# A change to a kernel

A Trainium2 kernel in Tile. Each change is traced through the code before it is run; then its result is given, and at the end why.

## The inputs

From the reference program:

~~~python
D_MODEL = 1024
BATCH = 1
SEQ = 2048
DEPTH = 1
CTX_LEN = 256
GRID_W = 64
W_CONV = D_MODEL
W_LRU = D_MODEL
LRU_BLOCKS = 8
LRU_BW = W_LRU // LRU_BLOCKS
CONV_A_WIDTH = 3
CONV_B_WIDTH = 4
LRU_C = 8.0
RMS_EPS = 1e-6
PROJ_WIDTHS = (W_CONV, W_CONV, W_CONV, W_CONV, W_LRU, W_LRU, D_MODEL, D_MODEL)
SPLIT_POINTS = tuple(int(v) for v in np.cumsum(PROJ_WIDTHS)[:-1])
D_IN = int(sum(PROJ_WIDTHS))
kernel_name = "hybrid_shortconv_rglru_dit_block"
_drawn_inputs = setup_inputs
def setup_inputs(seed: int = 0) -> dict:
    key = jax.random.key(seed)
    ks = jax.random.split(key, 20)
    f32 = jnp.float32
    nrm = lambda k, shape, s: jax.random.normal(k, shape, f32) * s
    x = nrm(ks[0], (BATCH, SEQ, D_MODEL), 1.0)
    c = nrm(ks[1], (BATCH, D_MODEL), 1.0)
    ctx = nrm(ks[2], (BATCH, CTX_LEN, D_MODEL), 1.0)
    c_ctx = nrm(ks[3], (D_MODEL,), 1.0)
    w_ada = nrm(ks[4], (DEPTH, D_MODEL, 3 * D_MODEL), D_MODEL ** -0.5)
    b_ada = nrm(ks[5], (DEPTH, 3 * D_MODEL), 0.02)
    norm_g = 1.0 + nrm(ks[6], (DEPTH, D_MODEL), 0.05)
    w_in = nrm(ks[7], (DEPTH, D_MODEL, D_IN), D_MODEL ** -0.5)
    conv3_w = nrm(ks[8], (DEPTH, CONV_A_WIDTH, W_CONV), CONV_A_WIDTH ** -0.5)
    conv4_w = nrm(ks[9], (DEPTH, CONV_B_WIDTH, W_LRU), CONV_B_WIDTH ** -0.5)
    conv4_b = nrm(ks[10], (DEPTH, W_LRU), 0.02)
    lru_wr = nrm(ks[11], (DEPTH, 2, LRU_BLOCKS, LRU_BW, LRU_BW), LRU_BW ** -0.5)
    lru_br = nrm(ks[12], (DEPTH, 2, W_LRU), 0.02)
    lru_wi = nrm(ks[13], (DEPTH, 2, LRU_BLOCKS, LRU_BW, LRU_BW), LRU_BW ** -0.5)
    lru_bi = nrm(ks[14], (DEPTH, 2, W_LRU), 0.02)
    a_pow = jax.random.uniform(ks[15], (DEPTH, 2, W_LRU), f32, 0.9, 0.999)
    base = a_pow ** (1.0 / LRU_C)
    lru_lambda = jnp.log(base) - jnp.log1p(-base)
    w_out_a = nrm(ks[16], (DEPTH, W_CONV, D_MODEL), W_CONV ** -0.5)
    w_out_b = nrm(ks[17], (DEPTH, W_LRU, D_MODEL), W_LRU ** -0.5)
    w_o = nrm(ks[18], (DEPTH, D_MODEL, D_MODEL), D_MODEL ** -0.5)
    final_g = 1.0 + nrm(ks[19], (D_MODEL,), 0.05)
    return {"x": x, "c": c, "ctx": ctx, "c_ctx": c_ctx, "w_ada": w_ada, "b_ada": b_ada,
            "norm_g": norm_g, "w_in": w_in, "conv3_w": conv3_w, "conv4_w": conv4_w,
            "conv4_b": conv4_b, "lru_wr": lru_wr, "lru_br": lru_br, "lru_wi": lru_wi,
            "lru_bi": lru_bi, "lru_lambda": lru_lambda, "w_out_a": w_out_a,
            "w_out_b": w_out_b, "w_o": w_o, "final_g": final_g}
def setup_inputs(seed=0):
    import zlib
    import numpy as np
    out = dict(_drawn_inputs(seed))
    spreads = {}
    factors = {'ctx': 10.762, 'lru_br': 26.868, 'lru_bi': 8.0}
    for name, (base, spread) in spreads.items():
        noise = np.random.default_rng([zlib.crc32(name.encode()), seed]).standard_normal(out[name].shape)
        drawn = base * np.exp(spread * noise) if base else spread * noise
        out[name] = __import__('jax').numpy.asarray(drawn.astype(out[name].dtype))
    for name, factor in factors.items():
        out[name] = (out[name] * factor).astype(out[name].dtype)
    return out
~~~

## The kernel

This version passes the check below. Lines that stand in the diff are not repeated here, as marked.

~~~python
from contextlib import ExitStack
import concourse.bass as bass
import concourse.tile as tile
from concourse import mybir
from concourse._compat import with_exitstack
F32 = mybir.dt.float32
F32R = mybir.dt.float32r
AF = mybir.ActivationFunctionType
ALU = mybir.AluOpType
PSUM = bass.MemoryType.PSUM
P = 128
D = 1024
K = D // P
SEQ = 2048
CTX = 256
T = 512
NT = SEQ // T
ROW = 64
EPS = 1e-6
PARAMS = (("g", K), ("bada", 3 * K), ("w3", 3 * K), ("w4", 4 * K), ("b4", K), ("br", 2 * K),
# ... lines 21 to 27 stand in the diff
    def load(dst, src):
        nc.sync.dma_start(out=dst, in_=src)
    def stt(o, a, s, b, op0, op1, **kw):
        dve.scalar_tensor_tensor(o, a, s, b, op0=op0, op1=op1, **kw)
    M, AD, SU = ALU.mult, ALU.add, ALU.subtract
    ps = ctx.enter_context(tc.tile_pool(name="ps", bufs=6, space=PSUM))
    bd = ctx.enter_context(tc.tile_pool(name="bd", bufs=2, space=PSUM))
    cst = ctx.enter_context(tc.tile_pool(name="cst", bufs=1))
    big = ctx.enter_context(tc.tile_pool(name="big", bufs=4))
    wp = ctx.enter_context(tc.tile_pool(name="wp", bufs=2))
    def acc(name):
        return ps.tile([P, T], F32, tag="acc", name=name)
    h_dram = tc.dram_tile([2, P, K, T], F32, name="h_dram")
    pk_dram = tc.dram_tile([K, 2, P, 3, T], F32, name="pk_dram")
    yl_dram = tc.dram_tile([K, NT, P, T], F32, name="yl_dram")
    pa_dram = tc.dram_tile([K, NT, P, T], F32, name="pa_dram")
# ... lines 44 to 49 stand in the diff
        o += n
    def col(nme, j):
        return pv[nme][:, j:j + 1]
    ones = cst.tile([P, P], F32, name="ones")
    dve.memset(ones, 1.0)
    epsd = cst.tile([P, 1], F32, name="epsd")
    dve.memset(epsd, EPS)
    sc = cst.tile([P, K, 2], F32, name="sc")
    A(sc[:, :, 0], pv["c"], AF.Sigmoid)
    A(sc[:, :, 1], pv["cc"], AF.Sigmoid)
    dve.tensor_mul(sc[:, :, 0], sc[:, :, 0], pv["c"])
    dve.tensor_mul(sc[:, :, 1], sc[:, :, 1], pv["cc"])
    ns = cst.tile([P, 2 * K], F32, name="ns")
    hs = cst.tile([P, 2 * K], F32, name="hs")
# ... lines 64 to 87 stand in the diff
            order += [win[4 * K + c], win[2 * K + c], win[c], win[K + c], win[3 * K + c]]
        order += [win[6 * K + d] for d in range(K)]
        order += [woa[d] for d in range(K)]
    for hf in range(2):
        order += [win[5 * K + c] for c in range(K)]
# ... lines 93 to 100 stand in the diff
        for a, b in ((wh, xh), (wl, xh), (wh, xl)):
# ... lines 102 to 125 stand in the diff
    def bcast_sum(src):
        a = acc("ss")
        n = src.shape[-1]
        pe.matmul(a[:, :n], ones, src, start=True, stop=True)
        return a[:, :n]
    def pq(tag, name, dt=F32R):
# ... lines 132 to 158 stand in the diff
        q = s0.tile([P, 2 * K], F32, name="q")
        stt(t0, lam, -1.0, lam, M, ALU.max)
        A(t0, t0, AF.Exp, scale=-1.0)
        dve.tensor_scalar(q, t0, 2.0, None, op0=AD)
        dve.reciprocal(q, q)
        dve.tensor_mul(q, q, t0)
        dve.tensor_mul(t0, q, q)
        dve.memset(t1, 1.0 / 19)
        for j in range(17, 0, -2):
            dve.tensor_mul(t1, t1, t0)
            dve.tensor_scalar(t1, t1, 1.0 / j, None, op0=AD)
        dve.tensor_mul(t1, t1, q)
        dve.tensor_scalar(q, lam, -1.0, 0.0, op0=M, op1=ALU.max)
# ... lines 172 to 323 stand in the diff
                        dve.tensor_copy(st[:, c, 0:1], pk[:, 2, T - 1:T])
                        if half == 1:
                            for tt in (1, 0):
                                pk = S[tt]
                                init = st[:, c, 1:2] if tt else S[1][:, 1, 0:1]
                                scan(pk[:, 1, ::-1], pk[:, 0, ::-1], pk[:, 1, ::-1], init)
# ... lines 330 to 512 stand in the diff
    import concourse.tile as _tile
    from concourse import mybir as _mybir
    from concourse.bass_utils import run_bass_kernel_spmd as _run
    g = {k: _np.asarray(v) for k, v in inputs.items()}
    def cols(v):
        return v.reshape(-1, P).T
    def blocks(w):
        return w.reshape(K, P, -1, P).transpose(2, 1, 0, 3)
    par = _np.concatenate([cols(v) for v in (
# ... lines 522 to 531 stand in the diff
        "wgate": wa[:, 2 * D:].T.reshape(K, P, D),
        "crow": g["c"].reshape(1, D),
        "win": blocks(g["w_in"][0]),
        "woa": blocks(g["w_out_a"][0]),
        "wob": blocks(g["w_out_b"][0]),
        "wo": blocks(g["w_o"][0]),
        "lru": lw.transpose(2, 3, 0, 1, 4).reshape(K, P, 4, P),
    }
    feed = {k: _np.ascontiguousarray(v) for k, v in feed.items()}
    nc = _bacc.Bacc("TRN2", target_bir_lowering=False, num_devices=1)
    args = [nc.dram_tensor(k, v.shape, _mybir.dt.from_np(v.dtype), kind="ExternalInput").ap()
            for k, v in feed.items()]
    o = nc.dram_tensor("outT", (K, P, SEQ), F32, kind="ExternalOutput").ap()
    with _tile.TileContext(nc) as tc:
        trunk(tc, *args, o)
    r = _run(nc, [feed], core_ids=[0])
    y = r.results[0]["outT"]
    return _np.ascontiguousarray(y.reshape(D, SEQ).T).reshape(1, SEQ, D)
~~~

## The check

Each version is built for the chip and then run in the instruction-level simulator with its race detector on. The run must end, and the outputs must be finite and agree with the reference within bounds. A version can fail by a data race, a semaphore race, a deadlock, NaN or inf, wrong values, a read of memory that it has not written, or a refusal by the build. The simulator fills memory that was never written with NaN and refuses most reads of bytes that still belong to an earlier tile. Tile gives a tile its slot at its first write; tiles of one tag take their slots in the order in which the code first writes them, while other ready work may be reordered; a deadlock over slots is found when the kernel is built. The race detector takes semaphore waits and drains, with what follows from them, as order. Queue order serves between TensorE's matmuls and transposes, except in the row-tile case below; on another engine it does not order a compute instruction's write after an earlier compute instruction's read, whatever the distance. It also counts as data races, when nothing orders them, two engines on one PSUM bank and 32-partition quadrant, reads included; two matmuls from different row tiles of one tiling mode into one bank and quadrant; and two Pool instructions in which different Q7 cores both read or both write the same 16 partitions, the cores being counted from each operand's start partition. A wait on an engine's compute instruction covers its earlier compute instructions. Most reads of SBUF or PSUM bytes last written under another tensor's name are refused, padding included.

## Change 1, to the kernel above

~~~diff
--- before.py
+++ after.py
@@ -21,7 +21,7 @@
           ("bi", 2 * K), ("lam", 2 * K), ("fg", K), ("c", K), ("cc", K))
 NPAR = sum(n for _, n in PARAMS)
 @with_exitstack
-def trunk(ctx: ExitStack, tc: tile.TileContext, par, xT, ctxT, wada, wgate, crow, win, woa, wob, wo, lru, out):
+def trunk(ctx: ExitStack, tc: tile.TileContext, par, eye2, xT, ctxT, wada, wgate, crow, win, woa, wob, wo, lru, out):
     nc = tc.nc
     act, dve, pe = nc.scalar, nc.vector, nc.tensor
     A = act.activation
@@ -44,6 +44,8 @@
     ctx.enter_context(tc.manual_schedule())
     pr = cst.tile([P, NPAR], F32, name="pr")
     load(pr, par)
+    eye = cst.tile([2, 2], F32, name="eye")
+    load(eye, eye2)
     pv, o = {}, 0
     for nme, n in PARAMS:
         pv[nme] = pr[:, o:o + n]
@@ -64,24 +66,6 @@
     st = cst.tile([P, K, 2], F32, name="st")
     ab = cst.tile([P, 2, 2, K], F32, name="ab")
     gate = cst.tile([P, K], F32, name="gate")
-    class Stream:
-        def __init__(self, srcs):
-            self.srcs, self.raw, self.hl = srcs, {}, {}
-        def fetch(self, i):
-            if i < len(self.srcs) and i not in self.raw:
-                r = wp.tile([P, K, P], F32, tag="wr", name=f"wr{i}")
-                load(r, self.srcs[i])
-                self.raw[i] = r
-        def split(self, i):
-            if i >= len(self.srcs):
-                return
-            self.fetch(i)
-            hi = wp.tile([P, K, P], F32R, tag="wh", name=f"wh{i}")
-            lo = wp.tile([P, K, P], F32R, tag="wl", name=f"wl{i}")
-            A(hi, self.raw[i], AF.Copy)
-            dve.tensor_sub(lo, self.raw[i], hi)
-            self.hl[i] = (hi, lo)
-            self.fetch(i + 1)
     order = []
     for hf in range(2):
         for c in range(K):
@@ -93,8 +77,24 @@
         order += [win[7 * K + d] for d in range(K)]
         order += [wob[d] for d in range(K)]
         order += [wo[d] for d in range(K)]
-    ws = Stream(order)
-    pos = [0]
+    raws, parts, special = {}, {}, {}
+    def fetch(i):
+        if i < len(order) and i not in raws:
+            raws[i] = wp.tile([P, K, P], F32, tag="wr", name=f"wr{i}")
+            load(raws[i], order[i])
+    def split(i):
+        if i >= len(order):
+            return
+        fetch(i)
+        if i in special:
+            hi, lo = special[i]()
+        else:
+            hi = wp.tile([P, K, P], F32R, tag="wh", name=f"wh{i}")
+            lo = wp.tile([P, K, P], F32R, tag="wl", name=f"wl{i}")
+        A(hi, raws[i], AF.Copy)
+        dve.tensor_sub(lo, raws[i], hi)
+        parts[i] = (hi, lo)
+        fetch(i + 1)
     def gemm(dst, w, x):
         (wh, wl), (xh, xl) = w, x
         n = 0
@@ -102,24 +102,13 @@
             for k in range(K):
                 pe.matmul(dst, a[:, k, :], b[:, k, :], start=n == 0, stop=n == 3 * K - 1)
                 n += 1
-    def block(x, after, mid=None, pre=None):
-        i = pos[0]
-        pos[0] += 1
-        w = ws.hl.pop(i)
-        if pre:
-            pre(ws.raw[i])
-        for t in range(2):
-            a = acc(f"a{i}_{t}")
-            gemm(a, w, x[t])
-            if t == 0:
-                ws.split(i + 1)
-            if mid:
-                mid(t)
-            after(t, a)
-        ws.raw.pop(i)
+    def unit(i, t, x):
+        a = acc(f"a{i}_{t}")
+        gemm(a, parts[i], x[t])
+        return a
     def rsq(dst, ss, tmp):
-        A(dst, ss, AF.Sqrt, bias=epsd, scale=1.0 / D)
-        dve.reciprocal(dst, dst)
+        A(dst, ss, AF.Ln, bias=epsd, scale=1.0 / D)
+        A(dst, dst, AF.Exp, scale=-0.5)
         stt(tmp, dst, -0.5 / D, dst, M, M)
         stt(tmp, ss, D * EPS, tmp, AD, M)
         stt(dst, tmp, 1.5, dst, AD, M)
@@ -132,27 +121,35 @@
         return big.tile([P, K, T], dt, tag=tag, name=name)
     def pair(tag, name):
         return [(pq(tag, f"{name}{t}h"), pq(tag, f"{name}{t}l")) for t in range(2)]
-    def mod(x, k, v=0):
-        dve.tensor_scalar(x, x, ab[:, v, 0, k:k + 1], ab[:, v, 1, k:k + 1], op0=M, op1=AD)
+    lag = []
+    def flush():
+        while lag:
+            lag.pop(0)()
     def put(dst, k, x):
-        A(dst[0][:, k, :], x, AF.Copy)
-        dve.tensor_sub(dst[1][:, k, :], x, dst[0][:, k, :])
+        hi, lo = dst[0][:, k, :], dst[1][:, k, :]
+        A(hi, x, AF.Copy)
+        lag.append(lambda: dve.tensor_sub(lo, x, hi))
+    def put_h(dst, k, x):
+        hi, lo = dst[0][:, k, :], dst[1][:, k, :]
+        b = ab[:, 0, 1, k:k + 1]
+        A(hi, x, AF.Identity, bias=b)
+        lag.append(lambda: stt(lo, x, b, hi, AD, SU))
+    def mod(x, rs, k, v=0):
+        stt(x, x, ab[:, v, 0, k:k + 1], rs, M, M)
     hT = pair("P", "hA")
     cxs = ExitStack()
     cx = cxs.enter_context(tc.tile_pool(name="cx", bufs=1))
     with tc.tile_pool(name="s0", bufs=1) as s0:
         xs = [pq("Q", f"xs{t}", F32) for t in range(2)]
-        load(xs[0], xT[0])
+        hc = cx.tile([P, K, CTX], F32, name="hc")
         wcs = {}
         def wload(m):
-            wcs[m] = s0.tile([P, K, 2, 2 * P], F32, tag="wc", name=f"wc{m}", bufs=2)
+            wcs[m] = s0.tile([P, K, 4 * P], F32, tag="wc", name=f"wc{m}", bufs=2)
             load(wcs[m], wada[m])
         wload(0)
         wload(1)
-        hc = cx.tile([P, K, CTX], F32, name="hc")
+        load(xs[0], xT[0])
         load(hc, ctxT)
-        load(xs[1], xT[1])
-        ws.fetch(0)
         lam = pv["lam"]
         t0 = s0.tile([P, 2 * K], F32, name="t0")
         t1 = s0.tile([P, 2 * K], F32, name="t1")
@@ -172,152 +169,179 @@
         stt(t1, t1, 2.0, q, M, AD)
         dve.tensor_scalar(ns, t1, -8.0, None, op0=M)
         dve.tensor_scalar(hs, t1, 4.0, None, op0=M)
-        sq = s0.tile([P, T], F32, name="sq")
-        tm = s0.tile([P, T], F32, name="tm")
-        def norm(x, n, name):
-            s = s0.tile([P, T], F32, tag="ssum", name=f"ssum{name}", bufs=2)[:, :n]
+        rss = {}
+        def sums(x, n, key):
+            s = rss[key] = s0.tile([P, n], F32, name=f"rs{key}")
             A(s, x[:, 0, :], AF.Square)
             for k in range(1, K):
-                A(sq[:, :n], x[:, k, :], AF.Square)
-                dve.tensor_add(s, s, sq[:, :n])
-            rsq(s, bcast_sum(s), tm[:, :n])
+                sq = s0.tile([P, T], F32, tag="sq", name="sq", bufs=2)[:, :n]
+                A(sq, x[:, k, :], AF.Square)
+                dve.tensor_add(s, s, sq)
+        def rs_of(key, n):
+            rsq(rss[key], bcast_sum(rss[key]), s0.tile([P, T], F32, tag="sq", name="tm", bufs=2)[:, :n])
+        mods = acc("mods")
+        mv = mods[:, :32].rearrange("p (m a j v) -> p m a j v", m=4, a=2, j=2)
+        rows = {}
+        def matvec(m):
+            r = acc(f"row{m}")[:2, :]
             for k in range(K):
-                dve.tensor_mul(x[:, k, :], x[:, k, :], s)
-        norm(xs[0], T, 0)
-        mods = acc("mods")
-        mv = mods[:, :4 * 2 * 2 * 2].rearrange("p (m a j v) -> p m a j v", m=4, a=2, j=2)
-        for m in range(4):
-            if m >= 2:
-                wload(m)
+                pe.matmul(r, sc[:, k, :], wcs[m][:, k, :], start=k == 0, stop=k == K - 1)
+            rows[m] = s0.tile([2, 4 * P], F32, tag="rows", name=f"rows{m}", bufs=2)
+            A(rows[m], r, AF.Copy)
+        def turn(m):
             for a in range(2):
                 for j in range(2):
-                    for k in range(K):
-                        pe.matmul(mv[:, m, a, j, :], wcs[m][:, k, a, j * P:(j + 1) * P], sc[:, k, :],
-                                  start=k == 0, stop=k == K - 1)
-        norm(hc, CTX, 2)
-        norm(xs[1], T, 1)
-        for v in range(2):
-            for j in range(2):
-                s_, b_ = ab[:, v, 0, j::2], ab[:, v, 1, j::2]
-                dve.tensor_add(s_, mv[:, :, 0, j, v], pv["bada"][:, K + j:2 * K:2])
-                stt(s_, s_, 1.0, pv["g"][:, j::2], AD, M)
-                dve.tensor_add(b_, mv[:, :, 1, j, v], pv["bada"][:, j:K:2])
-        ws.split(0)
+                    q_ = (2 * a + j) * P
+                    pe.matmul(mv[:, m, a, j, :], rows[m][:, q_:q_ + P], eye, start=True, stop=True)
+            k = 2 * m
+            for v in range(2):
+                s_, b_ = ab[:, v, 0, k:k + 2], ab[:, v, 1, k:k + 2]
+                dve.tensor_add(s_, mv[:, m, 0, :, v], pv["bada"][:, K + k:K + k + 2])
+                dve.tensor_add(b_, mv[:, m, 1, :, v], pv["bada"][:, k:k + 2])
+                stt(s_, s_, 1.0, pv["g"][:, k:k + 2], AD, M)
+        def hbuild(t, m):
+            for k in (2 * m, 2 * m + 1):
+                mod(xs[t][:, k, :], rss[t], k)
+                put_h(hT[t], k, xs[t][:, k, :])
+        matvec(0)
+        matvec(1)
+        wload(2)
+        wload(3)
+        fetch(0)
+        load(xs[1], xT[1])
+        fetch(1)
+        sums(xs[0], T, 0)
+        rs_of(0, T)
+        turn(0)
+        hbuild(0, 0)
+        sums(hc, CTX, 2)
+        rs_of(2, CTX)
+        matvec(2)
+        turn(1)
+        hbuild(0, 1)
+        matvec(3)
+        turn(2)
+        hbuild(0, 2)
+        split(0)
+        turn(3)
+        hbuild(0, 3)
+        flush()
+        load(h_dram[0], xs[0])
+        sums(xs[1], T, 1)
+        first = [unit(0, 0, hT)]
+        split(1)
+        first.append(unit(1, 0, hT))
+        rs_of(1, T)
+        for m in range(4):
+            hbuild(1, m)
+        flush()
+        load(h_dram[1], xs[1])
         for k in range(K):
-            mod(hc[:, k, :], k, 1)
-        for t in range(2):
-            for k in range(K):
-                mod(xs[t][:, k, :], k)
-                put(hT[t], k, xs[t][:, k, :])
-            load(h_dram[t], xs[t])
+            mod(hc[:, k, :], rss[2], k, 1)
+            dve.tensor_scalar(hc[:, k, :], hc[:, k, :], ab[:, 1, 1, k:k + 1], None, op0=AD)
     for half in range(2):
+        base = half * 7 * K
         ya = pair("Q", f"ya{half}")
         with tc.tile_pool(name=f"lp{half}", bufs=1) as lp:
             def lt(tag, bufs=1, shape=(P, T), dt=F32):
                 return lp.tile(list(shape), dt, tag=tag, name=tag, bufs=bufs)
-            for c in range(K):
-                wr = lt("br", 1, (P, 4, P))
-                load(wr, lru[c])
-                bh = lt("bh", 1, (P, 4, P), F32R)
-                bl = lt("bl", 1, (P, 4, P), F32R)
-                A(bh, wr, AF.Copy)
-                dve.tensor_sub(bl, wr, bh)
+            def scan(o, a, u, init):
+                dve.tensor_tensor_scan(o, a, u, init, op0=M, op1=AD)
+            wrs = {}
+            def bd_fetch(c):
+                if c < K:
+                    wrs[c] = lt("br", 1, (P, 4, P))
+                    load(wrs[c], lru[c])
+            bd_fetch(0)
+            def step(c):
                 S = {}
-                def conv4(a, xc, n, r):
+                i0 = base + 5 * c
+                def bd_split():
+                    S["bw"] = lt("bh", 1, (P, 4, P), F32R), lt("bl", 1, (P, 4, P), F32R)
+                    A(S["bw"][0], wrs[c], AF.Copy)
+                    dve.tensor_sub(S["bw"][1], wrs[c], S["bw"][0])
+                    bd_fetch(c + 1)
+                def conv4(a, xc, r):
                     A(xc, a, AF.Identity, scale=col("w4", 2 * K + c), bias=col("b4", c))
                     av = a.rearrange("p (g r) -> p g r", r=r)
                     xv = xc.rearrange("p (g r) -> p g r", r=r)
                     stt(xv[:, :, 2:], av[:, :, :r - 2], col("w4", c), xv[:, :, 2:], M, AD)
                     stt(xv[:, :, 1:], av[:, :, :r - 1], col("w4", K + c), xv[:, :, 1:], M, AD)
                     stt(xv[:, :, :r - 1], av[:, :, 1:], col("w4", 3 * K + c), xv[:, :, :r - 1], M, AD)
-                def split_x(xc, n):
-                    xh, xl = lt("xh", 1, dt=F32R), lt("xl", 1, dt=F32R)
-                    A(xh[:, :n], xc, AF.Copy)
-                    dve.tensor_sub(xl[:, :n], xc, xh[:, :n])
-                    return xh[:, :n], xl[:, :n]
-                def bdmm(dst, g, x):
-                    for n, (w, v) in enumerate(((bh, x[0]), (bl, x[0]), (bh, x[1]))):
-                        pe.matmul(dst, w[:, g, :], v, start=n == 0, stop=n == 2)
-                def gates(t, d, g, n=T):
-                    r, i, a = S[t, d]
-                    for j, (dst, b) in enumerate(((r, "br"), (i, "bi"))):
-                        A(dst, g[j], AF.Sigmoid, bias=col(b, d * K + c))
-                def decay(t, dirs=(0, 1)):
-                    for d in dirs:
-                        r, i, a = S[t, d]
-                        A(a, r, AF.Exp, scale=ns[:, d * K + c:d * K + c + 1])
-                        A(r, r, AF.Tanh, scale=hs[:, d * K + c:d * K + c + 1])
-                    for d in dirs:
-                        A(S[t, d][0], S[t, d][0], AF.Sqrt)
-                def drive(t, xc):
-                    for d in range(2):
-                        r, i, a = S[t, d]
-                        dve.tensor_mul(i, i, xc)
-                        stt(r, a, 1.0, r, AD, M)
-                        dve.tensor_mul(i, i, r)
+                def split_x(xc):
+                    n = xc.shape[-1]
+                    xh, xl = lt("xh", 1, dt=F32R)[:, :n], lt("xl", 1, dt=F32R)[:, :n]
+                    A(xh, xc, AF.Copy)
+                    dve.tensor_sub(xl, xc, xh)
+                    S["x"] = (xh, xl)
                 def alloc_gates(t, n=T):
                     pk = lt("pk", 2, (P, 3, T))
                     S[t, 0] = [lt(x)[:, :n] for x in ("rf", "if", "af")]
                     S[t, 1] = [lt("rb")[:, :n], pk[:, 1, :n], pk[:, 0, :n]]
                     S[t] = pk
-                def scan(o, a, u, init):
-                    dve.tensor_tensor_scan(o, a, u, init, op0=M, op1=AD)
-                def bdpair(t, d, x, n=T):
-                    g = []
+                def bdmm(t, d, n=T):
+                    (bh, bl), (xh, xl) = S["bw"], S["x"]
+                    S["g"] = g = []
+                    p_ = bd.tile([P, T], F32, tag="bd", name="bdp") if n < T else None
                     for j in range(2):
-                        p_ = bd.tile([P, T], F32, tag="bd", name="bdp")[:, :n]
-                        bdmm(p_, 2 * d + j, x)
-                        g.append(p_)
-                    gates(t, d, g, n)
-                if half == 0:
-                    def pre(raw):
-                        a = acc("ac")[:, :CTX]
-                        for k in range(K):
-                            pe.matmul(a, raw[:, k, :], hc[:, k, :], start=k == 0, stop=k == K - 1)
-                        xc = lt("xc", 2)[:, :CTX]
-                        conv4(a, xc, CTX, CTX)
-                        S["cx"] = (xc, split_x(xc, CTX))
-                else:
-                    pre = None
-                def mid_l(t):
-                    if half == 0 and t == 0:
-                        xc, x = S["cx"]
-                        alloc_gates("c", CTX)
-                        for d in range(2):
-                            bdpair("c", d, x, CTX)
-                        decay("c")
-                        drive("c", xc)
-                        pk = S["c"]
-                        r, i, a = S["c", 0]
-                        scan(pk[:, 2, :CTX], a, i, 0.0)
-                        dve.tensor_copy(st[:, c, 0:1], pk[:, 2, CTX - 1:CTX])
-                        r, i, a = S["c", 1]
-                        scan(i[:, ::-1], a[:, ::-1], i[:, ::-1], 0.0)
-                        dve.tensor_copy(st[:, c, 1:2], i[:, 0:1])
-                def aft_l(t, a):
-                    xc = lt("xc", 2)
-                    conv4(a, xc, T, ROW)
-                    S["xc", t] = xc
-                    if t == 0:
-                        S["x"] = split_x(xc, T)
-                block(hT, aft_l, mid_l, pre)
-                def mid_g(t):
-                    if t == 0:
-                        alloc_gates(0)
-                    bdpair(0, t, S["x"])
-                    if t == 1:
-                        S["x"] = split_x(S["xc", 1], T)
-                        decay(0)
-                def aft_g(t, a):
+                        if n < T:
+                            q_ = p_[:, j * n:(j + 1) * n]
+                        else:
+                            q_ = bd.tile([P, T], F32, tag="bd", name="bdp")
+                        for m, (w, v) in enumerate(((bh, xh), (bl, xh), (bh, xl))):
+                            pe.matmul(q_, w[:, 2 * d + j, :], v, start=m == 0, stop=m == 2)
+                        g.append(q_)
+                def sig(t, d):
+                    for q_, dst, b in zip(S["g"], S[t, d], ("br", "bi")):
+                        A(dst, q_, AF.Sigmoid, bias=col(b, d * K + c))
+                def decay(t):
+                    for d in range(2):
+                        r, i, a = S[t, d]
+                        A(a, r, AF.Exp, scale=ns[:, d * K + c:d * K + c + 1])
+                        A(r, r, AF.Tanh, scale=hs[:, d * K + c:d * K + c + 1])
+                    for d in range(2):
+                        A(S[t, d][0], S[t, d][0], AF.Sqrt)
+                def drive(t, xc, d):
+                    r, i, a = S[t, d]
+                    dve.tensor_mul(i, i, xc)
+                    stt(r, a, 1.0, r, AD, M)
+                    dve.tensor_mul(i, i, r)
+                def cx_gemm():
+                    a = acc("ac")[:, :CTX]
+                    for k in range(K):
+                        pe.matmul(a, raws[i0][:, k, :], hc[:, k, :], start=k == 0, stop=k == K - 1)
+                    S["xcc"] = lt("xc", 2)[:, :CTX]
+                    conv4(a, S["xcc"], CTX)
+                    split_x(S["xcc"])
+                def cx_bd():
+                    alloc_gates("c", CTX)
+                    for d in range(2):
+                        bdmm("c", d, CTX)
+                        sig("c", d)
+                def cx_scan():
+                    decay("c")
+                    pk = S["c"]
+                    drive("c", S["xcc"], 0)
+                    r, i, a = S["c", 0]
+                    scan(pk[:, 2, :CTX], a, i, 0.0)
+                    dve.tensor_copy(st[:, c, 0:1], pk[:, 2, CTX - 1:CTX])
+                    drive("c", S["xcc"], 1)
+                    r, i, a = S["c", 1]
+                    scan(i[:, ::-1], a[:, ::-1], i[:, ::-1], 0.0)
+                    dve.tensor_copy(st[:, c, 1:2], i[:, 0:1])
+                def conv_x(t, a):
+                    S["xc", t] = lt("xc", 2)
+                    conv4(a, S["xc", t], ROW)
+                def gc(t, a):
                     S["gc", t] = lt("gc", 2)
                     A(S["gc", t], a, AF.Copy)
-                block(hT, aft_g, mid_g)
-                def finish(t):
+                def scans(t):
                     pk = S[t]
-                    drive(t, S["xc", t])
+                    drive(t, S["xc", t], 0)
                     r, i, a = S[t, 0]
                     init = st[:, c, 0:1] if t == 0 else S[0][:, 2, T - 1:T]
                     scan(pk[:, 2, :], a, i, init)
+                    drive(t, S["xc", t], 1)
                     if half == 0:
                         load(pk_dram[c, t], pk)
                     if t == 1:
@@ -330,183 +354,337 @@
                                 dve.tensor_add(pk[:, 2, :], pk[:, 2, :], pk[:, 1, :])
                                 load(yl_dram[c, 2 + tt], pk[:, 2, :])
                             dve.tensor_copy(st[:, c, 1:2], S[0][:, 1, 0:1])
-                def conv3(t):
+                def conv3(t, a):
                     cv = S["gc", t]
-                    y = lt("cn", 2)
+                    dve.tensor_mul(cv, a, cv)
+                    y = S["y", t] = lt("cn", 2)
                     dve.tensor_scalar(y, cv, col("w3", K + c), None, op0=M)
                     cv_, yv = (z.rearrange("p (g r) -> p g r", r=ROW) for z in (cv, y))
                     stt(yv[:, :, 1:], cv_[:, :, :ROW - 1], col("w3", c), yv[:, :, 1:], M, AD)
                     stt(yv[:, :, :ROW - 1], cv_[:, :, 1:], col("w3", 2 * K + c), yv[:, :, :ROW - 1], M, AD)
-                    S["y", t] = y
-                def mid_v(t):
-                    if t == 0:
-                        alloc_gates(1)
-                    bdpair(1, t, S["x"])
-                def aft_v(t, a):
-                    dve.tensor_mul(S["gc", t], a, S["gc", t])
-                    conv3(t)
-                    if t == 0:
-                        finish(0)
-                    else:
-                        decay(1)
-                block(hT, aft_v, mid_v)
-                def aft_b(t, a):
+                def gb(t, a):
                     dve.tensor_mul(S["y", t], S["y", t], a)
-                    if t == 0:
-                        finish(1)
-                block(hT, aft_b)
-                def aft_z(t, a):
+                def za(t, a):
                     sg = lt("sg", 2)
                     A(sg, a, AF.Sigmoid)
                     dve.tensor_mul(sg, sg, a)
                     dve.tensor_mul(S["y", t], S["y", t], sg)
+                    flush()
                     put(ya[t], c, S["y", t])
-                block(hT, aft_z)
+                if half == 0 and c == 0:
+                    bd_split()
+                    conv_x(0, first[0])
+                    gc(0, first[1])
+                    cx_gemm()
+                    a = unit(i0, 1, hT)
+                    split(i0 + 2)
+                    cx_bd()
+                    cx_scan()
+                    conv_x(1, a)
+                    a = unit(i0 + 1, 1, hT)
+                    split(i0 + 3)
+                    gc(1, a)
+                    split_x(S["xc", 0])
+                    alloc_gates(0)
+                    a = unit(i0 + 2, 0, hT)
+                    bdmm(0, 0)
+                    sig(0, 0)
+                    bdmm(0, 1)
+                    sig(0, 1)
+                    decay(0)
+                    split_x(S["xc", 1])
+                    conv3(0, a)
+                    scans(0)
+                else:
+                    if half == 0:
+                        cx_gemm()
+                    a = unit(i0, 0, hT)
+                    bd_split()
+                    if half == 0:
+                        cx_bd()
+                    conv_x(0, a)
+                    if half == 0:
+                        cx_scan()
+                    split_x(S["xc", 0])
+                    flush()
+                    a = unit(i0, 1, hT)
+                    split(i0 + 2)
+                    conv_x(1, a)
+                    a = unit(i0 + 1, 0, hT)
+                    gc(0, a)
+                    alloc_gates(0)
+                    bdmm(0, 0)
+                    sig(0, 0)
+                    a = unit(i0 + 1, 1, hT)
+                    bdmm(0, 1)
+                    split(i0 + 3)
+                    gc(1, a)
+                    sig(0, 1)
+                    split_x(S["xc", 1])
+                    decay(0)
+                    a = unit(i0 + 2, 0, hT)
+                    conv3(0, a)
+                    scans(0)
+                a = unit(i0 + 2, 1, hT)
+                alloc_gates(1)
+                bdmm(1, 0)
+                split(i0 + 4)
+                sig(1, 0)
+                conv3(1, a)
+                a = unit(i0 + 3, 0, hT)
+                bdmm(1, 1)
+                sig(1, 1)
+                decay(1)
+                gb(0, a)
+                a = unit(i0 + 3, 1, hT)
+                split(i0 + 5)
+                gb(1, a)
+                scans(1)
+                a = unit(i0 + 4, 0, hT)
+                za(0, a)
+                a = unit(i0 + 4, 1, hT)
+                split(i0 + 6)
+                za(1, a)
+            for c in range(K):
+                step(c)
+            flush()
         if half == 0:
             cxs.close()
         with tc.tile_pool(name=f"op{half}", bufs=1) as op:
-            sgs = {}
-            rst = {}
-            def aft_m(d):
-                def f(t, a):
-                    if half == 0:
-                        n = 2 * d + t
-                        tt, k = 2 + n // K, n % K
-                        xp = op.tile([P, T], F32, tag="xp", name="xp", bufs=3)
-                        load(xp, xT[tt, :, k, :])
-                        if k == 0:
-                            rst[tt] = op.tile([P, T], F32, tag=f"ss{tt}", name=f"ss{tt}")
-                            A(rst[tt], xp, AF.Square)
+            sgs, rst, xps = {}, {}, {}
+            def xfetch(n):
+                if half == 0 and n < 16:
+                    xps[n] = op.tile([P, 2, T], F32, tag="xp", name=f"xp{n}", bufs=3)
+                    load(xps[n], xT[2 + n % 8 // 4, :, 2 * (n % 4):2 * (n % 4) + 2, :])
+            xfetch(0)
+            xfetch(1)
+            i0 = base + 5 * K
+            for n in range(2 * K):
+                d, t = n // 2, n % 2
+                a = unit(i0 + d, t, hT)
+                if t:
+                    split(i0 + d + 2)
+                s = sgs[d, t] = op.tile([P, T], F32, tag="sm", name="sm", bufs=16)
+                A(s, a, AF.Sigmoid)
+                if half == 0 and n < 8:
+                    tt, x = 2 + n // 4, xps.pop(n)
+                    if n % 4 == 0:
+                        rst[tt] = op.tile([P, T], F32, tag=f"ss{tt}", name=f"ss{tt}")
+                    for j in range(2):
+                        if n % 4 == 0 and j == 0:
+                            A(rst[tt], x[:, 0, :], AF.Square)
                         else:
-                            A(xp, xp, AF.Square)
-                            dve.tensor_add(rst[tt], rst[tt], xp)
-                    s = op.tile([P, T], F32, tag="sm", name="sm", bufs=16)
-                    A(s, a, AF.Sigmoid)
-                    sgs[d, t] = s
-                return f
-            for d in range(K):
-                block(hT, aft_m(d))
+                            A(x[:, j, :], x[:, j, :], AF.Square)
+                            dve.tensor_add(rst[tt], rst[tt], x[:, j, :])
+                    xfetch(n + 2)
+                if half == 0 and n in (8, 10):
+                    tt = 2 + (n - 8) // 2
+                    rsq(rst[tt], bcast_sum(rst[tt]), op.tile([P, T], F32, tag="tm", name="tm2"))
             if half == 0:
                 hN = pair("P", "hB")
-                tm2 = op.tile([P, T], F32, tag="xp", name="tm2", bufs=3)
-                for tt in (2, 3):
-                    rsq(rst[tt], bcast_sum(rst[tt]), tm2)
-            def aft_o(d):
-                def f(t, a):
-                    s = sgs[d, t]
-                    dve.tensor_mul(s, s, a)
-                    load(pa_dram[d, 2 * half + t], s)
-                    if half == 0:
-                        n = 2 * d + t
-                        tt, k = n // K, n % K
-                        xp = op.tile([P, T], F32, tag="xp", name="xp2", bufs=3)
-                        load(xp, xT[2 + tt, :, k, :])
-                        dve.tensor_mul(xp, xp, rst[2 + tt])
-                        mod(xp, k)
-                        put(hN[tt], k, xp)
-                return f
-            for d in range(K):
-                block(ya, aft_o(d))
+            i0 = base + 6 * K
+            for n in range(2 * K):
+                d, t = n // 2, n % 2
+                a = unit(i0 + d, t, ya)
+                if t:
+                    split(i0 + d + 2)
+                s = sgs[d, t]
+                dve.tensor_mul(s, s, a)
+                load(pa_dram[d, 2 * half + t], s)
+                if half == 0 and n < 8:
+                    x, tt = xps.pop(8 + n), n // 4
+                    for j in range(2):
+                        k = 2 * (n % 4) + j
+                        mod(x[:, j, :], rst[2 + tt], k)
+                        put_h(hN[tt], k, x[:, j, :])
+                    flush()
+                    xfetch(n + 10)
         if half == 0:
             hT = hN
+    bp = ctx.enter_context(tc.tile_pool(name="bp", bufs=1))
+    tail = []
+    def w4(name):
+        return bp.tile([P, 2, T], F32, tag="w4", name=name, bufs=8)
+    def tmp(name):
+        return bp.tile([P, T], F32, tag="tp", name=name, bufs=7)
+    lds, ldq = [], []
     for half in (1, 0):
-        with tc.tile_pool(name=f"bp{half}", bufs=1) as bp:
-            yb = pair("Q" if half else "P", f"yb{half}")
-            def w4(name):
-                return bp.tile([P, 2, T], F32, tag="w4", name=name, bufs=8)
-            def ld(src, d):
-                x = bp.tile([P, 2, T], F32, tag="ld", name="ld", bufs=2)
-                load(x, src)
-                return x
-            def tmp(name):
-                return bp.tile([P, T], F32, tag="tp", name=name, bufs=4)
-            def halfsrc(dr, d):
-                return dr[d, 2 * half:2 * half + 2].rearrange("t p n -> p t n")
+        h2 = slice(2 * half, 2 * half + 2)
+        lds += [yl_dram[d, h2].rearrange("t p n -> p t n") for d in range(K)]
+        lds += [pa_dram[d, h2].rearrange("t p n -> p t n") for d in range(K)]
+        if half == 1:
+            lds += [xT[h2, :, d, :].rearrange("t p n -> p t n") for d in range(K)]
+        else:
+            lds += [xT[t, :, 2 * j:2 * j + 2, :] for t in (1, 0) for j in range(4)]
+    def ld_fetch():
+        if lds:
+            x = bp.tile([P, 2, T], F32, tag="ld", name="ld", bufs=2)
+            load(x, lds.pop(0))
+            ldq.append(x)
+    def ld():
+        x = ldq.pop(0)
+        ld_fetch()
+        return x
+    def norm_out(zt, ss, n, dsts):
+        rsq(ss, bcast_sum(ss), tmp("tm3")[:, :n])
+        out_jobs = []
+        for d in range(K):
+            def job(d=d):
+                z = zt(d)
+                stt(z, z, col("fg", d), ss, M, M)
+                if dsts(d):
+                    load(*dsts(d))
+            out_jobs.append(job)
+        return out_jobs
+    for half in (1, 0):
+        base = 14 * K + (1 - half) * 4 * K
+        yb = pair("Q" if half else "P", f"yb{half}")
+        if half == 1:
+            ld_fetch()
+            cb = w4("cb")
+            cv = cb.rearrange("p t n -> p (t n)")
+            sb = w4("sb")
+            sv = sb.rearrange("p t n -> p (t n)")
+            load(cv, crow.broadcast_to([P, D]))
+            A(sv, cv, AF.Sigmoid)
+            dve.tensor_mul(cv, cv, sv)
+        for c in range(K):
             if half == 1:
-                cb = w4("cb")
-                cv = cb.rearrange("p t n -> p (t n)")
-                sb = w4("sb")
-                sv = sb.rearrange("p t n -> p (t n)")
-                load(cv, crow.broadcast_to([P, D]))
-                A(sv, cv, AF.Sigmoid)
-                dve.tensor_mul(cv, cv, sv)
-            def aft_zb(c):
-                yl = ld(halfsrc(yl_dram, c), c)
-                if half == 1:
-                    wg = w4("wg").rearrange("p t n -> p (t n)")
-                    load(wg, wgate[c])
-                def f(t, a):
-                    s = tmp("sz")
-                    A(s, a, AF.Sigmoid)
-                    dve.tensor_mul(s, s, a)
-                    dve.tensor_mul(s, s, yl[:, t, :])
-                    put(yb[t], c, s)
-                    if half == 1 and t == 0:
-                        stt(wg, wg, 1.0, cv, M, M, accum_out=gate[:, c:c + 1])
-                return f
-            for c in range(K):
-                block(hT, aft_zb(c))
+                wg = w4("wg").rearrange("p t n -> p (t n)")
+                load(wg, wgate[c])
+            yl = ld()
+            for t in range(2):
+                a = unit(base + c, t, hT)
+                if t:
+                    split(base + c + 2)
+                flush()
+                s = tmp("sz")
+                A(s, a, AF.Sigmoid)
+                dve.tensor_mul(s, s, a)
+                dve.tensor_mul(s, s, yl[:, t, :])
+                put(yb[t], c, s)
+                if half == 1 and t == 0:
+                    stt(wg, wg, 1.0, cv, M, M, accum_out=gate[:, c:c + 1])
+                if tail:
+                    tail.pop(0)()
+        flush()
+        while tail:
+            tail.pop(0)()
+        if half == 1:
+            dve.tensor_add(gate, gate, pv["bada"][:, 2 * K:])
+        sgs, pks = {}, {}
+        def pk_fetch(n):
+            if half == 1 and n < 2 * K:
+                pks[n] = [tmp("pk") for _ in range(3)]
+                for j in range(3):
+                    load(pks[n][j], pk_dram[n // 2, 1 - n % 2, :, j, :])
+        pk_fetch(0)
+        i0 = base + K
+        for n in range(2 * K):
+            d, t = n // 2, n % 2
+            if t == 0:
+                sgs[d] = w4("smb")
+            a = unit(i0 + d, t, hT)
+            if t:
+                split(i0 + d + 2)
+            A(sgs[d][:, t, :], a, AF.Sigmoid)
             if half == 1:
-                dve.tensor_add(gate, gate, pv["bada"][:, 2 * K:])
-            sgs = {}
-            def aft_mb(d):
-                s = sgs[d] = w4("smb")
-                def f(t, a):
-                    A(s[:, t, :], a, AF.Sigmoid)
-                    if half == 1:
-                        pk = bp.tile([P, 3, T], F32, tag="pk", name="pkb", bufs=1)
-                        load(pk, pk_dram[d, 1 - t])
-                        init = st[:, d, 1:2]
-                        dve.tensor_tensor_scan(pk[:, 1, ::-1], pk[:, 0, ::-1], pk[:, 1, ::-1], init,
-                                               op0=M, op1=AD)
-                        dve.tensor_copy(st[:, d, 1:2], pk[:, 1, 0:1])
-                        dve.tensor_add(pk[:, 2, :], pk[:, 2, :], pk[:, 1, :])
-                        load(yl_dram[d, 1 - t], pk[:, 2, :])
-                return f
+                pk_fetch(n + 1)
+                ab_, ub, hf = pks.pop(n)
+                dve.tensor_tensor_scan(ub[:, ::-1], ab_[:, ::-1], ub[:, ::-1], st[:, d, 1:2], op0=M, op1=AD)
+                dve.tensor_copy(st[:, d, 1:2], ub[:, 0:1])
+                dve.tensor_add(hf, hf, ub)
+                load(yl_dram[d, 1 - t], hf)
+        mg = pair("P" if half else "Q", f"mg{half}")
+        i0 = base + 2 * K
+        for d in range(K):
+            pa = ld()
+            for t in range(2):
+                a = unit(i0 + d, t, yb)
+                if t:
+                    split(i0 + d + 2)
+                flush()
+                s = tmp("mgt")
+                dve.tensor_mul(s, sgs[d][:, t, :], a)
+                dve.tensor_add(s, s, pa[:, t, :])
+                put(mg[t], d, s)
+        flush()
+        i0 = base + 3 * K
+        zs = {}
+        if half == 1:
+            hT = pair("Q", "hC")
+            hxs = {}
+            def hx_fetch(n):
+                if n < 2 * K:
+                    hxs[n] = tmp("hx")
+                    load(hxs[n], h_dram[n // K, :, n % K, :])
+            ssq = [tmp(f"ssq{t}") for t in range(2)]
+            hx_fetch(0)
+            hx_fetch(1)
             for d in range(K):
-                block(hT, aft_mb(d))
-            mg = pair("P" if half else "Q", f"mg{half}")
-            def aft_ob(d):
-                pa = ld(halfsrc(pa_dram, d), d)
-                def f(t, a):
-                    s = tmp("mgt")
-                    dve.tensor_mul(s, sgs[d][:, t, :], a)
-                    dve.tensor_add(s, s, pa[:, t, :])
-                    put(mg[t], d, s)
-                return f
-            for d in range(K):
-                block(yb, aft_ob(d))
-            if half == 1:
-                hT = pair("Q", "hC")
-            zs = {}
-            sqp = bp.tile([P, 3, T], F32, tag="pk", name="sqp", bufs=1)
-            ssq = [sqp[:, t, :] for t in range(2)]
-            def aft_wo(d):
-                xt = ld(xT[2 * half:2 * half + 2, :, d, :].rearrange("t p n -> p t n"), d)
+                xt = ld()
                 z = zs[d] = w4("z")
-                def f(t, a):
+                for t in range(2):
+                    n = 2 * d + t
+                    a = unit(i0 + d, t, mg)
+                    if t:
+                        split(i0 + d + 2)
                     stt(z[:, t, :], a, gate[:, d:d + 1], xt[:, t, :], M, AD)
+                    flush()
+                    hx = hxs.pop(n)
+                    put_h(hT[n // K], n % K, hx)
+                    hx_fetch(n + 2)
                     if d == 0:
                         A(ssq[t], z[:, t, :], AF.Square)
                     else:
                         s = tmp("sqt")
                         A(s, z[:, t, :], AF.Square)
                         dve.tensor_add(ssq[t], ssq[t], s)
-                    if half == 1:
-                        n = 2 * d + t
-                        hx = tmp("hx")
-                        load(hx, h_dram[n // K, :, n % K, :])
-                        put(hT[n // K], n % K, hx)
-                return f
-            for d in range(K):
-                block(mg, aft_wo(d))
-            tm3 = tmp("tm3")
-            for t in range(2):
-                rsq(ssq[t], bcast_sum(ssq[t]), tm3)
-            for d in range(K):
-                for t in range(2):
-                    stt(zs[d][:, t, :], zs[d][:, t, :], col("fg", d), ssq[t], M, M)
-                load(out[d, :, 2 * half * T:(2 * half + 2) * T].rearrange("p (t n) -> p t n", t=2), zs[d])
+            flush()
+            def start(t, zs=zs, ssq=ssq):
+                tail.extend(norm_out(
+                    lambda d: zs[d][:, t, :], ssq[t], T,
+                    lambda d: (out[d, :, (2 + t) * T:(3 + t) * T], zs[d][:, t, :])))
+            tail.append(lambda: (start(0), start(1)))
+        else:
+            for j in range(K):
+                def dest(j=j):
+                    if "w" not in zs:
+                        zs["w"] = [pq("P", f"wo{n}") for n in range(4)]
+                    q_ = slice((j % 4) * P, (j % 4 + 1) * P)
+                    return [zs["w"][2 * h + j // 4][:, :, q_] for h in range(2)]
+                if j >= 2:
+                    special[i0 + j] = dest
+            for t, n0, n in ((1, 0, T), (0, 0, T // 2), (0, T // 2, T // 2)):
+                ss = tmp("ss")[:, :n]
+                sl = slice(n0, n0 + n)
+                for d in range(K):
+                    if n0 == 0 and d % 2 == 0:
+                        zs[t, d // 2] = w4("z")
+                        zs["x", t, d // 2] = ld()
+                    z, xt = zs[t, d // 2][:, d % 2, sl], zs["x", t, d // 2][:, d % 2, sl]
+                    a = acc("ao")[:, :n]
+                    gemm(a, parts[i0 + d], [v[:, :, sl] for v in mg[t]])
+                    if t:
+                        split(i0 + d + 2)
+                    stt(z, a, gate[:, d:d + 1], xt, M, AD)
+                    if d == 0:
+                        A(ss, z, AF.Square)
+                    else:
+                        s = tmp("sqt")[:, :n]
+                        A(s, z, AF.Square)
+                        dve.tensor_add(ss, ss, s)
+                    if tail:
+                        tail.pop(0)()
+                def begin(t=t, n0=n0, n=n, ss=ss, sl=sl):
+                    tail.extend(norm_out(
+                        lambda d: zs[t, d // 2][:, d % 2, sl], ss, n,
+                        lambda d: d % 2 and (
+                            out[d - 1:d + 1, :, t * T + n0:t * T + n0 + n].rearrange("d p n -> p d n"),
+                            zs[t, d // 2][:, :, sl])))
+                tail.append(begin)
+            while tail:
+                tail.pop(0)()
 def kernel(**inputs):
     import numpy as _np
     import concourse.bacc as _bacc
@@ -522,10 +700,11 @@
         g["norm_g"], g["b_ada"], g["conv3_w"], g["conv4_w"], g["conv4_b"], g["lru_br"], g["lru_bi"],
         g["lru_lambda"], g["final_g"], g["c"], g["c_ctx"])], axis=1)
     wa = g["w_ada"][0]
-    ss = wa[:, :2 * D].reshape(K, P, 2, 4, 2 * P)[:, :, ::-1].transpose(3, 1, 0, 2, 4)
+    ss = wa[:, :2 * D].reshape(K, P, 2, 4, 2 * P)[:, :, ::-1].transpose(3, 1, 0, 2, 4).reshape(4, P, K, 4 * P)
     lw = _np.stack([g["lru_wr"][0], g["lru_wi"][0]], axis=1)
     feed = {
         "par": par,
+        "eye2": _np.eye(2, dtype=_np.float32),
         "xT": g["x"][0].reshape(NT, T, K, P).transpose(0, 3, 2, 1),
         "ctxT": g["ctx"][0].reshape(CTX, K, P).transpose(2, 1, 0),
         "wada": ss,
~~~

### Trace

1. Hunks in order.
 - `trunk` gains `eye2`; `eye` [2,2] joins `cst`.
 - `Stream` and `block` become `fetch`/`split`/`unit` on tags `wr`, `wh`, `wl`, with a `special` destination.
 - `rsq` uses Ln and Exp.
 - `put`/`put_h` defer their low part through `lag`.
 - The setup computes modulation rows [2,512] and turns them with `eye`, using tags `wc`, `rows`, `sq` and bank tile `mods`.
 - The LRU stage becomes `step(c)` on the `lp` tags.
 - The `op` stage takes `xp` as [P,2,T], bufs=3, through `xfetch`.
 - The back stage gets one pool `bp`: `w4` 8, `tp` 7, `ld` 2, with queues `lds`/`ldq`, a deferred `tail`, and half 0 done in three column passes.
 - The host reshapes `wada` and feeds `eye2`.

2. New operands. `pe.matmul(r, sc[:, k, :], wcs[m][:, k, :])` has lhsT [128,2] and rhs [128,512], and the output is [2,512], one bank. `A(rows[m], r, AF.Copy)` brings it to SBUF. The turn multiplies lhsT [2,128] by `eye` [2,2] into `mv[:, m, a, j, :]`, [128,2]. Each turn is a closed group, so a cleared bit of a finished group loses nothing. The row layout on the host is k, then a, then 256 columns, so `q_ = (2 * a + j) * P` matches. `eye` is loaded before use. These operands are legal.

3. `rsq`: exp(-0.5·ln(ss/D+eps)) is the reciprocal root, and the Newton lines follow. `mod` multiplies by scale and by `rs`; `put_h` adds the bias to both parts and takes hi from the sum. Context adds its bias by `tensor_scalar`. The values agree in form.

4. Space in `bp`, in bytes per partition. `big` holds P and Q, 4 slots each of 16384: 131072. `wp` holds 6 × 4096 = 24576. `bp` holds 8 × 4096 + 2 × 4096 + 7 × 2048 = 55296. That makes 210944. `cst`: `pr` has 168 columns, 672; `ones` 512; the rest, with small tiles padded to 32, about 480. The total is near 212608 against about 208 KiB, the usable size the Trainium skill gives in its SBUF page. It fits narrowly. The `s0` stage (32 KiB `wc`, 8 KiB `hc`, about 13 KiB more) also fits beside the 152 KiB.

5. Weight slots at the start. `split(0)` fetches wr1, and `split(1)` fetches wr2 while `raws[0]` still awaits `cx_gemm`. Can wr2 get a slot? wr1 is free once `split(1)` has read it. Even if wr2 had to wait for wr0, `cx_gemm` on TensorE needs only `hc`, wr0 and a bank, none of them behind that load. No cycle arises.

6. Deferred low parts. In `step`, `za(1)` leaves one subtraction of `S["y", 1]`. The next step calls `flush()` before `conv3` writes new `cn` tiles, and after the last step a `flush()` stands. In the `wo` loop of half 1 the live `tp` tiles are two `ssq`, hx n, n+1, n+2 and one `sqt`: six of seven. In the scan loop, `pk_fetch(n+1)` gives six. Both close.

7. Large tags. `hN` takes P after the last `unit(..., hT)` of the `m` loop; `yb` for half 1 takes Q after `ya`; `mg` takes P, `hC` takes Q; half 0 puts `yb` on P and `mg` on Q. `zs["w"]` takes four P tiles at `split(i0 + 2)`, after the last read of `yb`. For j = 0 and 1 the parts sit in `wh`/`wl` and stay live through all three passes; j ≥ 2 goes to `special`, so neither slot is wanted again. The weights are kept for the third pass.

8. `w4` in half 0: `smb` uses eight and is drained by the `mg` loop. `zs[t, d // 2]` then makes four for t=1 and four for t=0: eight. The third pass reuses the t=0 tiles. This closes.

9. Are the x tiles kept in the same way? The lines are `if n0 == 0 and d % 2 == 0: ... zs["x", t, d // 2] = ld()`, and for every pass `xt = ... zs["x", t, d // 2][:, d % 2, sl]`. The passes are `(1, 0, T)`, `(0, 0, T // 2)`, `(0, T // 2, T // 2)`. The third pass has n0 = 256, so it calls no `ld()` and reads the four tiles fetched in the second pass, at columns 256:512. The tag is `tag="ld", ... bufs=2`.

10. The slots by hand. Call the tiles x(t,j).
 - Pass 1: each x(1,j) is read at d=2j and 2j+1 only. At d=6, `ld()` returns x(1,3) and fetches x(0,0) into the slot of x(1,2).
 - Pass 2, d=0: `ld()` pops x(0,0) and fetches x(0,1) into the slot of x(1,3), whose last read was pass 1, d=7.
 - d=2: `ld()` pops x(0,1), and `ld_fetch` issues the load of x(0,2). Both slots hold x(0,0) and x(0,1).
 - x(0,0) is last read by the `stt` of pass 3, d=0 and 1; x(0,1) by pass 3, d=2 and 3. Neither is released before then.
 - Pass 2, d=4: `stt(z, a, gate[:, d:d + 1], xt, M, AD)` reads x(0,2), which cannot be loaded.

11. Can anything escape this? Could the pass 3 `stt` run ahead? It stands after pass 2, d=4 in the VectorE stream, and `tc.manual_schedule()` is in force. A reordering would also need the pass 3 work to finish before x(0,2) is written. The pass 3 `a = acc("ao")` banks come after pass 2's banks in one tag of six: a pass 3, d=0 bank is first written after those of d=4 to 7 in pass 2, and these are freed only by their stalled `stt`s. With banks for pass 2, d=4 to 7 and pass 3, d=0 and 1 all six are taken, so freeing x(0,0) alone is arguable. Program order on VectorE settles it: the load waits for a reader that stands behind an instruction waiting for that load.

12. Remaining places. The output jobs return falsy for even d and store pairs at odd d, which is sound. `tail` holds 17 entries for 16 trips, and the `while tail` drains the last before `smb` needs `w4`. `ldq` order matches use: yl, pa, xT for half 1, then for half 0. The `yl_dram` rows for half 0 are stored in the half 1 scan loop before their fetch.

13. Weighing. No earlier refusal or wrong value was found; space is tight but fits. The `ld` tag needs four live tiles and has two slots, a cycle on the written order, which the build meets before any simulation. The forecast is a deadlock over slots.

Verdict before the run: it deadlocks (chance of passing: 4 in 100).

### Result

The version deadlocked.

~~~text
DeadlockException: Deadlock detected!
Tile ld_13913 (needed by I-13914, InstDMACopy from kernel.py::29) is waiting for a slot of tag 'ld' (without tag= or offset=, a tile's tag is its name) of pool 'bp' (bufs=2); all of that tag's slots are held by ld_13783, ld_13845.
If the tiles on a line above must be live at the same time, raise bufs= for their tag or give some of them another tag.
  line 724, in kernel: with _tile.TileContext(nc) as tc:
~~~

## Trying a fix

Step 10 found it: `ld_13913`, likely x(0,2), is the tile that DMA I-13914 needs; holders `ld_13783` and `ld_13845` are likely x(0,0) and x(0,1), kept for the third pass. With space nearly full (step 4), refetching per pass suits better than two more slots.

~~~diff
--- before.py
+++ after.py
@@ -516,5 +516,5 @@
             lds += [xT[h2, :, d, :].rearrange("t p n -> p t n") for d in range(K)]
         else:
-            lds += [xT[t, :, 2 * j:2 * j + 2, :] for t in (1, 0) for j in range(4)]
+            lds += [xT[t, :, 2 * j:2 * j + 2, :] for t in (1, 0, 0) for j in range(4)]
     def ld_fetch():
         if lds:
@@ -660,6 +660,7 @@
                 sl = slice(n0, n0 + n)
                 for d in range(K):
-                    if n0 == 0 and d % 2 == 0:
-                        zs[t, d // 2] = w4("z")
+                    if d % 2 == 0:
+                        if n0 == 0:
+                            zs[t, d // 2] = w4("z")
                         zs["x", t, d // 2] = ld()
                     z, xt = zs[t, d // 2][:, d % 2, sl], zs["x", t, d // 2][:, d % 2, sl]
~~~

Each x tile is now read only at d=2j and 2j+1 of its own pass, so a prefetch always reuses a slot whose readers stand earlier. The queue holds 12 entries for 12 `ld()` calls in half 0's last stage, and z stays at eight `w4` tiles. No space is added. The remaining risk is a second fault the build had not reached, such as a race or a wrong value in the large rewrite; the recount found none. Chance of passing: 85 in 100.

The patched version passed the check.

The run confirms that refetching x in each pass lets the build order the program and that no second fault showed under the check; the patched version was not run on a chip. The patch cures the fault and keeps the three passes. It gives up the reuse of the t=0 x tiles: four more loads, and both t=0 passes load full width for half the columns. Which tiles the message's ids stand for stays likely, not shown.

## Why change 1 failed

The rule is that, at each load, a tag's slots must cover the tile being loaded and every earlier tile whose last reader cannot run before the first reader of that tile. Here the load of x(0,2) needed a third slot: x(0,0) and x(0,1) were kept for the third pass, and `bufs=2` gives two. Before the change each block of the output stage loaded one x tile with `ld(...)` and both of its trips read it, so no tile outlived its block and two slots sufficed.

On a chip. The build stops while the instructions are being ordered, so no program exists and nothing reaches a chip.

The trace in hindsight. Steps 9 and 10 decided it.

Step 5 is false in "`split(0)` fetches wr1": the setup calls `fetch(1)` before `split(0)`, so the `fetch(i + 1)` inside `split(0)` does nothing. The argument about wr2 is not affected.

Step 9 is false in "the four tiles fetched in the second pass": the first t=0 tile is fetched in pass 1 at d=6, as step 10 has it, and only three in pass 2.

Step 12 is false in "The output jobs return falsy for even d": that holds for half 0's jobs. Half 1's `dsts` gives a store for all eight `d` of each `t`.

Step 11 rests on VectorE keeping written order under `tc.manual_schedule()`, whose effect is not printed. The result shows that no reordering escaped the cycle. The patched version keeps the same pool sizes and was built, so it bears out step 4's conclusion that the pools fit, though not its exact total.

To carry over. When a loop is split into passes and a later pass reuses tiles loaded in an earlier one, count at each load the tile being loaded and the earlier tiles that still have a reader which cannot run before that tile's first reader. The tag's `bufs` must be at least that count.
